# A change to a kernel

A Trainium2 kernel in Tile. Each change is traced through the code before it is run; then its result is given, and at the end why.

## The inputs

From the reference program:

~~~python
D_MODEL = 1024
BATCH = 1
SEQ = 256
DEPTH = 2
HEAD_DIM = 64
GDN_WIDTH = 3 * D_MODEL // 8
CONV_WIDTH = D_MODEL // 4
FOX_WIDTH = D_MODEL - GDN_WIDTH - CONV_WIDTH
MIX_WIDTH = GDN_WIDTH + CONV_WIDTH + FOX_WIDTH
GDN_HEADS = GDN_WIDTH // HEAD_DIM
FOX_HEADS = FOX_WIDTH // HEAD_DIM
GDN_SHORT_CONV = 4
GDN_CHUNK = 64
CONV_KERNEL = 31
FOX_BLOCK = 128
FFN_DENSE = ((8 * D_MODEL // 3 + 127) // 128) * 128
N_EXPERTS = 8
TOP_K = 2
FFN_EXPERT = 7 * D_MODEL // 2
MOE_BLOCK = 128
N_DENSE = (DEPTH + 1) // 2
N_MOE = DEPTH // 2
DEEPNORM_ALPHA = (2 * DEPTH) ** 0.25
DEEPNORM_BETA = (8 * DEPTH) ** -0.25
LN_EPS = 1e-5
NORM_EPS = 1e-6
IN_SIZES = (GDN_WIDTH, GDN_WIDTH, GDN_WIDTH, GDN_HEADS, GDN_HEADS, GDN_WIDTH,
            2 * CONV_WIDTH,
            FOX_WIDTH, FOX_WIDTH, FOX_WIDTH, FOX_HEADS)
IN_COLS = sum(IN_SIZES)
CHUNK = 64
WINDOW = 128
WIN_CHUNKS = WINDOW // CHUNK
BAND = (WIN_CHUNKS + 1) * CHUNK
ATTN_WIDTH = D_MODEL // 2
LRU_WIDTH = D_MODEL
def setup_inputs(seed=0):
    out = dict(first_inputs(seed))
    for name, value in second_inputs(seed + 1).items():
        if name != "x":
            out[name + "_2"] = value
    return out
def setup_inputs(seed=0):
    import zlib
    import numpy as np
    out = dict(_drawn_inputs(seed))
    spreads = {}
    factors = {'gdn_norm_w': 3.478,
     'cnv_dw_b': 3.565,
     'cnv_ln_g': 3.551,
     'cnv_ln_b': 7.442,
     'gate_bias_2': 3.543,
     'attn_sinks_2': 23.894,
     'lru_ba_2': 8.0,
     'lru_bx_2': 4.388,
     'mem_norm_2': 8.0,
     'conv_b_2': 2.873,
     'ffn2_norm_2': 4.315}
    for name, (base, spread) in spreads.items():
        noise = np.random.default_rng([zlib.crc32(name.encode()), seed]).standard_normal(out[name].shape)
        drawn = base * np.exp(spread * noise) if base else spread * noise
        out[name] = jnp.asarray(drawn.astype(out[name].dtype))
    for name, factor in factors.items():
        out[name] = (out[name] * factor).astype(out[name].dtype)
    return out
~~~

## The kernel

This version passes the check below. Parts that the changes do not touch are left out, as marked.

~~~python
import math
from contextlib import ExitStack
import numpy as np
import concourse.bass as bass
import concourse.tile as tile
from concourse import mybir
F32 = mybir.dt.float32
F32R = mybir.dt.float32r
BF16 = mybir.dt.bfloat16
I32 = mybir.dt.int32
AF = mybir.ActivationFunctionType
ALU = mybir.AluOpType
# ... lines 13 to 16 left out
KD = 8
# ... lines 18 to 28 left out
    same = (j // 64) == (c // 64)
# ... lines 30 to 77 left out
def _cols(v):
    return np.ascontiguousarray(np.asarray(v).reshape(-1, 128).T)
def _params(inp):
    cols, rows = {}, {}
    g = lambda n: np.asarray(inp[n])
    for l in range(2):
        cols[f"mix_scale{l}"] = _cols(g("mix_scale")[l])
        cw = g("gdn_conv_w")[l]
        cols[f"gcw{l}"] = cw.reshape(4, 9, 128).transpose(2, 1, 0).reshape(128, 36)
        nw = g("gdn_norm_w")[l]
        cols[f"gnw{l}"] = np.concatenate([nw, nw])[:, None]
        cols[f"cdw{l}"] = g("cnv_dw_w")[l].reshape(31, 2, 128).transpose(2, 1, 0).reshape(128, 62)
        for n in ("cnv_dw_b", "cnv_ln_g", "cnv_ln_b", "ln_mix_g", "ln_mix_b", "ln_ffn_g", "ln_ffn_b"):
            cols[f"{n}{l}"] = _cols(g(n)[l])
        z6 = np.zeros(6, np.float32)
        rows[f"sbias{l}"] = np.concatenate([g("gdn_dt_bias")[l], z6, g("fox_f_bias")[l]])
        rows[f"alog{l}"] = np.concatenate([g("gdn_a_log")[l], z6, z6])
        for n in ("ffn1_norm", "mix_norm", "gate_bias", "conv_b", "lru_ba", "lru_bx", "lru_lambda",
                  "mem_norm", "ffn2_norm"):
            cols[f"{n}_2{l}"] = _cols(g(n + "_2")[l])
        cols[f"cw2{l}"] = g("conv_w_2")[l].reshape(4, 8, 128).transpose(2, 1, 0).reshape(128, 32)
        rows[f"sinks{l}"] = g("attn_sinks_2")[l]
    cols["final_norm"] = _cols(g("final_norm_2"))
    rows["sgn"] = np.concatenate([np.ones(6), -np.ones(12)]).astype(np.float32)
    return cols, rows
def _pack(d, axis):
    offs, arrs, o = {}, [], 0
    for k, v in d.items():
        n = v.shape[-1]
        offs[k] = (o, n)
        arrs.append(v)
        o += n
    return offs, np.ascontiguousarray(np.concatenate(arrs, axis))
_SHAPES = {
    'mix_scale': (2, 1024), 'gdn_conv_w': (2, 4, 1152), 'gdn_a_log': (2, 6), 'gdn_dt_bias': (2, 6),
    'gdn_norm_w': (2, 64), 'cnv_dw_w': (2, 31, 256), 'cnv_dw_b': (2, 256), 'cnv_ln_g': (2, 256),
    'cnv_ln_b': (2, 256), 'fox_f_bias': (2, 6), 'ln_mix_g': (2, 1024), 'ln_mix_b': (2, 1024),
    'ln_ffn_g': (2, 1024), 'ln_ffn_b': (2, 1024), 'ffn1_norm_2': (2, 1024), 'mix_norm_2': (2, 1024),
    'gate_bias_2': (2, 3072), 'attn_sinks_2': (2, 8), 'conv_w_2': (2, 4, 1024), 'conv_b_2': (2, 1024),
    'lru_ba_2': (2, 1024), 'lru_bx_2': (2, 1024), 'lru_lambda_2': (2, 1024), 'mem_norm_2': (2, 1024),
    'ffn2_norm_2': (2, 1024), 'final_norm_2': (1024,),
}
_z = {k: np.zeros(s, np.float32) for k, s in _SHAPES.items()}
_c, _r = _params(_z)
P_OFF, _pa = _pack(_c, 1)
R_OFF, _ra = _pack(_r, 0)
P_N, R_N = _pa.shape[1], _ra.shape[0]
SMALL = {
    'x': (128, KD, T), 'mem': (128, KD, T), 'cst': C_ARR.shape, 'pc': (128, P_N), 'pr': (1, R_N),
    'wrt': (128, KD, NE), 'lru': (2, 2, 128, 8, 64),
}
STREAM = {
    's1': 2 * D * 3218 + 2 * D * D + 3 * D * FF,
    'sm': NE * 3 * D * FE,
# ... lines 132 to 148 stand in the diff
    def __init__(self, tc, nc, a, ctx):
        self.tc, self.nc, self.a, self.ctx = tc, nc, a, ctx
        self.log = {s: [] for s in STREAM}
        self.pos = {s: 0 for s in STREAM}
        self.cur = None
        ep = lambda **kw: ctx.enter_context(tc.tile_pool(**kw))
        self.base = ep(name="base", bufs=1)
        self.wp = ep(name="wp", bufs=1)
        self.pm = ep(name="pm", bufs=1, space=PSUM)
        self.ph = None
        self.more, self.nraw, self.apart, self.early = 0, 0, False, []
        self.lazy, self.nlazy, self.pin, self.free = None, 0, False, 0
    def act(self, out, in_, func, bias=0.0, scale=1.0, **kw):
        if func == AF.Copy:
            return self.nc.scalar.activation(out, in_, func, scale=scale, **kw)
        return self.nc.scalar.activation(out, in_, func, bias=bias, scale=scale, **kw)
    def tt(self, out, a, b, op):
        return self.nc.vector.tensor_tensor(out=out, in0=a, in1=b, op=op)
    def ts(self, out, a, s1, op0, s2=None, op1=None):
        if op1 is None:
            return self.nc.vector.tensor_scalar(out=out, in0=a, scalar1=s1, scalar2=None, op0=op0)
        return self.nc.vector.tensor_scalar(out=out, in0=a, scalar1=s1, scalar2=s2, op0=op0, op1=op1)
    def stt(self, out, a, s, b, op0, op1):
        return self.nc.vector.scalar_tensor_tensor(out=out, in0=a, scalar=s, in1=b, op0=op0, op1=op1)
    def mm(self, out, l, r, start, stop, **kw):
        return self.nc.tensor.matmul(out, lhsT=l, rhs=r, start=start, stop=stop, skip_group_check=True, **kw)
    def mm3(self, out, lp, rp, start, stop):
        (lh, ll), (rh, rl) = lp, rp
        self.mm(out, lh, rh, start, False)
        self.mm(out, lh, rl, False, False)
        self.mm(out, ll, rh, False, stop)
    def tr(self, out, in_):
        n = in_.shape[0]
        return self.nc.tensor.transpose(out, in_, self.c("ident")[:n, :n])
    def split(self, h, l, src, scale=None):
        if scale is None:
            return (self.act(h, src, AF.Copy),
                    self.tt(l, src, h.bitcast(F32), ALU.subtract))
        return (self.act(h, src, AF.Copy, scale=scale),
                self.stt(l, src, scale, h.bitcast(F32), ALU.mult, ALU.subtract))
    def c(self, n):
        o, w = C_OFF[n]
        return self.cst[:, o:o + w]
    def p(self, n, i=None):
        o, w = P_OFF[n]
        return self.pc[:, o:o + w] if i is None else self.pc[:, o + i:o + i + 1]
    def r(self, n):
        o, w = R_OFF[n]
        return self.pr[:, o:o + w]
    def setup(self):
        nc, a = self.nc, self.a
        self.pc = self.base.tile([128, P_N], F32, name="pc")
        self.pr = self.base.tile([128, R_N], F32, name="pr")
        self.cst = self.base.tile([128, C_N], F32, name="cst")
# ... lines 203 to 225 left out
    def setup3(self):
# ... lines 227 to 229 left out
        while self.ready < 2:
# ... lines 231 to 256 left out
    def run_pieces(self, st, pieces, pre=None):
        i = 0
        while i < len(pieces):
            n, j = 0, i
            while j < len(pieces) and n + pieces[j][4] <= (FIRST if pre and not i else CH):
# ... lines 262 to 266 left out
                raw = raw or self.load_chunk(st, pieces[i:j], n)
            else:
                raw = pre
            o = 0
            while i < j:
                w, m = 0, i
                while m < j and w + pieces[m][4] <= CS:
                    w += pieces[m][4]
                    m += 1
                hi = self.wp.tile([128, CS], F32R, name="hi", tag="hi", bufs=NHL)
                lo = self.wp.tile([128, CS], F32R, name="lo", tag="lo", bufs=NHL)
                two = (self.act(hi[:, :w], raw[:, o:o + w], AF.Copy),
                       self.tt(lo[:, :w], raw[:, o:o + w], hi[:, :w].bitcast(F32), ALU.subtract))
                self.free -= 1
                if self.pin and self.free < 0:
                    for inst in two:
                        self.tc.keep_in_program_order(inst)
                o += w
                w = 0
                for q in pieces[i:m]:
                    yield q, (hi[:, w:w + q[4]], lo[:, w:w + q[4]])
                    w += q[4]
                i = m
    def preload(self, st, pieces, m):
        i = 0
        for _ in range(m):
            n, j = 0, i
            while n + pieces[j][4] <= CH:
                n += pieces[j][4]
                j += 1
            self.early.append((pieces[i:j], self.load_chunk(st, pieces[i:j], n)))
            i = j
    def raw(self):
        if self.more and self.apart:
            return self.ph.tile([128, CH], F32, name="raw2", tag="raw2", bufs=self.more)
        if self.more:
            self.nraw += 1
            if self.nraw % (RAW + self.more) == 0 or self.nraw % (RAW + self.more) > RAW:
                return self.ph.tile([128, CH], F32, name="raw2", tag="raw2", bufs=self.more)
        return self.wp.tile([128, CH], F32, name="raw", tag="raw", bufs=RAW)
    def load_chunk(self, st, pieces, n):
        off = self.pos[st]
        self.pos[st] += 128 * n
        self.log[st].append((tuple(pieces), off, n))
        raw = self.raw()
        src = self.a[st][off:off + 128 * n].rearrange("(p n) -> p n", p=128)
        self.nc.sync.dma_start(out=raw[:, :n], in_=src)
        return raw
    def bank(self, tag="mm", shape=(2, 256), dt=F32):
        return self.pm.tile([128] + list(shape), dt, name="ps_" + tag, tag=tag, bufs=PSB[tag])
    def sb(self, shape, name, dt=F32, bufs=1):
        return self.ph.tile([128] + list(shape), dt, name=name, tag=name, bufs=bufs)
    def projS(self, st, groups, K_, rhs, evict, korder=None, hook=None, pre=None):
        order = korder or list(range(K_))
        pieces = self.pieces(groups, order)
        it = self.run_pieces(st, pieces, pre)
        i0 = 0
        self.pin, self.free = self.lazy is not None, FREE
        for g in groups:
            banks = [self.bank('mm' if j < PSB['mm'] else 'fx') for j in range((len(g) + 1) // 2)]
            for n, k in enumerate(order):
                for j in range(len(g)):
                    _, lp = next(it)
                    if j == 0:
                        rp = rhs(k)
                    self.mm3(banks[j // 2][:, j % 2], lp, rp, start=(n == 0 and (j % 2 == 0)), stop=(n == K_ - 1))
            self.pin, self.lazy = False, None
            if hook:
                hook()
            for j in range(0, len(g), 2):
                n = min(2, len(g) - j)
                evict(i0 + j, n, banks[j // 2][:, :n])
            i0 += len(g)
    def pieces(self, groups, order):
        return [(n, ix, k * 128, c0, 128) for g in groups for k in order for (n, ix, c0) in g]
    def projM(self, st, name, idx, col0, w, K_, lhs, evict):
        pieces = [(name, idx, k * 128, col0, w) for k in range(K_)]
        it = self.run_pieces(st, pieces)
        banks = [self.bank(shape=(512,)) for _ in range(2)]
        for k in range(K_):
            lh, ll = lhs(k)
            _, rp = next(it)
            for t in range(2):
                s = slice(t * 128, t * 128 + 128)
                self.mm3(banks[t][:, :w], (lh[:, s], ll[:, s]), rp, start=(k == 0), stop=(k == K_ - 1))
        for t in range(2):
            evict(t, banks[t][:, :w])
    def stats(self, n, mean, late_=LATE, st=None):
        st = self.bank("st", shape=(2, 2)) if st is None else st
        keep = {}
        def mms(c, src, start, stop):
            for t in range(2):
                self.mm(st[:, t, c:c + 1], src[:, t * 128:t * 128 + 128], self.c("one"), start=start and t == 0, stop=stop)
        def add(c, z):
            late, last = c >= max(1, n - late_), c == n - 1
            whole = last and not late
            if mean:
                if c == 0:
                    keep['z'] = z
                elif late:
                    if 'z' in keep:
                        mms(0, keep.pop('z'), True, False)
                    mms(0, z, False, last)
                else:
                    acc = keep.get('za')
                    if acc is None:
                        acc = keep['za'] = self.base.tile([128, T], F32, name="sz", tag="sz", bufs=1)
                    self.tt(acc, keep['z'], z, ALU.add)
                    keep['z'] = acc
                    if whole:
                        mms(0, acc, True, True)
            if c == 0:
                keep['q'] = self.base.tile([128, T], F32, name="sq", tag="sq", bufs=1)
                self.act(keep['q'], z, AF.Square)
                return
# ... lines 382 to 392 left out
    def rstd(self, var, name, o=None):
        if o is None:
# ... lines 395 to 415 left out
    def rms_finish(self, st, n=D, out=None):
# ... lines 417 to 423 left out
        R = out[0] if out else self.small([T], "R", bufs=2)
# ... lines 425 to 428 left out
    def new_hl(self):
        h = self.base.tile([128, KD, T], F32R, name="xh", tag="xh", bufs=1)
        l = self.base.tile([128, KD, T], F32R, name="xl", tag="xl", bufs=1)
# ... lines 432 to 434 left out
    def xhl(self, k):
        while self.lazy and self.nlazy < min(KD, k + AHEAD):
            self.lazy(self.nlazy)
            self.nlazy += 1
        return self.xh[:, k], self.xl[:, k]
    def phase(self):
        return self.tc.tile_pool(name="phase", bufs=1)
    def ffn(self, st, n1, n3, n2, idx, evict, rms=None, mid=None):
# ... lines 443 to 445 left out
        def ev(i, n, ps):
            f = i // 2
            R = box.get('R')
            if R is not None:
# ... lines 450 to 457 left out
        def rhs(k):
            pair = self.xhl(k)
# ... lines 460 to 462 left out
        self.projS(st, self.up_groups(n1, n3, idx), KD, rhs, ev)
# ... lines 464 to 466 left out
        self.projS(st, groups, KF, lambda k: (h[:, k], l[:, k]), evict)
# ... lines 468 to 481 left out
    def ln_apply(self, z, b, gname, bname, hl=True, gain=None):
# ... lines 483 to 494 left out
        self.lazy, self.nlazy = chunk, 0
        self.x, self.xh, self.xl = x, h, l
        return st
    def ffn_block1(self, l):
        with self.phase() as self.ph:
            z, st, ev = self.resid_ln()
            self.ffn('s1', 'ffn_w1', 'ffn_w3', 'ffn_w2', l, ev, mid=self.mem_stats)
# ... lines 502 to 516 left out
    def softmax_T(self, segs, sink=None, scale=1.0):
        ns = len(segs)
        m = self.small([2], "fmx", bufs=4)
        sm = self.small([2], "fsum", bufs=4)
        pp = self.ph.tile([128, 2, T], F32, name="fp", tag="fp", bufs=2)
        for j, (s, n) in enumerate(segs):
            self.nc.vector.tensor_reduce(out=m[:, j:j + 1], in_=s, axis=AX.X, op=ALU.max, negate=sink is None)
        if sink is not None:
# ... lines 525 to 529 left out
        if sink is not None:
# ... lines 531 to 551 left out
    def _mixer1(self, l, first):
# ... lines 553 to 557 left out
        qkv = [self.g2("qkv") for _ in range(3)]
# ... lines 559 to 563 left out
        def ev_qkv(i0, n, ps):
            for j in range(n):
                i = i0 + j
# ... lines 567 to 570 left out
                acc = self.tmp("cacc")
                self.act(acc, ps[:, j], AF.Copy, scale=self.p(f"gcw{l}", i * 4 + 3))
                for s in (1, 2, 3):
                    self.stt(acc[:, s:], ps[:, j, :T - s], self.p(f"gcw{l}", i * 4 + 3 - s), acc[:, s:], ALU.mult, ALU.add)
                self.act(qkv[i // 3][:, i % 3], acc, AF.Silu)
        cl = cols('gb', 2) + cols('q', 9)
        pre = None
        if first:
            pre = self.load_chunk('s1', [(n, ix, 0, c0, 128) for (n, ix, c0) in cl[:6]], FIRST)
            self.load_rest()
            self.split_x()
        self.projS('s1', [cl[:6], cl[6:8], cl[8:10], cl[10:]] if first else [cl[:10], cl[10:]], KD, self.xhl, ev_qkv, hook=self.setup2, pre=pre)
        a1 = self.small([2, 18], "a1", bufs=1)
        bc = lambda r: r[:, None, :].to_broadcast([128, 2, 18])
        def ev_v(t, ps):
            self.act(fv[:, t], ps[:, :384], AF.Copy)
            self.tt(a1[:, t], ps[:, 384:402], self.r(f"sbias{l}"), ALU.add)
        self.setup3()
        self.projM('s1', 'w_in_v', l, 0, 402, KD, self.xhl, ev_v)
        self.tt(a1, a1, bc(self.r("sgn")), ALU.mult)
        le = self.small([76], "le", bufs=1)
        lr, e1 = [le[:, i:j].rearrange("p (t c) -> p t c", t=2) for i, j in ((0, 24), (24, 60))]
        self.act(e1, a1, AF.Abs)
        n = 60
        if not self.once:
            self.act(le[:, 60:], self.lam, AF.Abs)
            for i in range(2):
                self.act(self.negA[i], self.r(f"alog{i}"), AF.Exp)
            n = 76
        self.act(le[:, 24:n], le[:, 24:n], AF.Exp, scale=-1.0)
        self.ts(le[:, 24:n], le[:, 24:n], 1.0, ALU.add)
        self.ts(lr, self.gdn_squares(qkv), 1e-6, ALU.add)
        self.act(le[:, :n], le[:, :n], AF.Ln)
        self.ts(lr, lr, -0.5, ALU.mult)
        if not self.once:
            sp = self.lspt
            self.ts(sp, self.lam, -1.0, ALU.mult, 0.0, ALU.max)
            self.tt(sp, sp, le[:, 60:], ALU.add)
            self.ts(sp, sp, -4.0, ALU.mult)
            self.once = True
        self.stt(a1, a1, 0.0, e1, ALU.max, ALU.add)
        val = self.small([2, 18], "val", bufs=1)
        self.stt(val, a1, -1.0, bc(self.negA[l]), ALU.mult, ALU.mult)
        g, lnb, logf = val[:, :, 0:6], val[:, :, 6:12], val[:, :, 12:18]
        def ev_rest(i0, n, ps):
            for j in range(n):
                i = i0 + j
                if i < 2:
                    self.stt(uu[:, i], gl[:, i], 1.0, ps[:, j], ALU.add, ALU.mult)
                elif i < 5:
                    self.act(fq[:, i - 2], ps[:, j], AF.Copy, scale=0.125)
                elif i < 8:
                    self.act(fk[:, i - 5], ps[:, j], AF.Copy)
                else:
                    self.act(G[:, i - 8], ps[:, j], AF.Copy)
        self.projS('s1', [cols('ga', 2)], KD, self.xhl, ev_rest)
        conv = self.conv_taps(l, uu)
        oS = self.gdn(l, qkv, lr, g, lnb, lambda n: [next(conv, None) for _ in range(n)])
        cl = cols('fq', 3) + cols('fk', 3) + cols('gate', 3)
        self.projS('s1', [cl[i:i + 2] for i in range(0, 9, 2)], KD, self.xhl, lambda i0, n, ps: ev_rest(i0 + 2, n, ps))
        mh, ml = self.new_hl()
        self.fox(l, fq, fk, fv, logf, mh, ml)
        self.conv_norm(l, G)
        self.act(G, G, AF.Silu)
        for i in range(2):
            self.split(mh[:, 3 + i], ml[:, 3 + i], G[:, 3 + i], self.p(f"mix_scale{l}", 3 + i))
        self.gdn_out(l, oS, G, mh, ml)
        if l == 1:
            self.router_weights(l)
        z, st, ev = self.resid_ln() if l == 0 else self.resid_moe()
        order = [5, 6, 7, 3, 4, 0, 1, 2]
        groups = [[('w_out', l, c * 128) for c in range(0, 6)]] + [[('w_out', l, c * 128)] for c in range(6, 8)]
        self.projS('s1', groups, KD, lambda k: (mh[:, k], ml[:, k]), ev, korder=order)
        if l == 1:
            self.routed = self.route(z, *st)
            return
        b = self.ln_finish(st, D, 1e-5)
        self.ln_apply(z, b, f"ln_mix_g{l}", f"ln_mix_b{l}")
    def g1(self, name):
        return self.ph.tile([128, 3, 128], F32, name=name, tag="g1", bufs=6)
    def g2(self, name, shape=(3, T)):
        return self.ph.tile([128] + list(shape), F32, name=name, tag="g2", bufs=NG2)
    def rows_r(self, src, ps_rows):
        n = src.shape[2]
        rx = self.ph.tile([128, 2, 128], F32, name="rx", tag="rx", bufs=1)
        self.nc.gpsimd.memset(rx, 0.0)
        hi = rx[:, :, 0:n]
        hr = self.small([2, 12], "rxh", F32R, bufs=1)
        self.act(hr[:, :, :n], src, AF.Copy)
        self.nc.vector.tensor_copy(out=hi, in_=hr[:, :, :n].bitcast(F32))
        self.tt(rx[:, :, 32:32 + n], src, hi, ALU.subtract)
        for t in range(2):
            self.tr(ps_rows[:, t], rx[:, t])
    def gdn_squares(self, qkv):
        ss = self.bank("sm", shape=(2, 12))
        for i in range(6):
            sq = self.tmp("zq")
            self.act(sq, qkv[i // 3][:, i % 3], AF.Square)
            for t in range(2):
                self.mm(ss[:, t, 2 * i:2 * i + 2], sq[:, t * 128:t * 128 + 128], self.c("hsel"),
                        start=(i == 0 and t == 0), stop=True)
        return ss
    def gdn(self, l, qkv, lr, g, lnb, fill):
        nc = self.nc
        q, k, v = qkv
        H = lambda i, par: 2 * i + par
        gcp = self.bank("sm", shape=(2, 12))
        for t in range(2):
            self.mm(gcp[:, t, 0:6], self.c("U64"), g[:, t], start=(t == 0), stop=True)
            self.mm(gcp[:, t, 6:12], self.c("B64"), g[:, t], start=False, stop=True)
        rv = self.small([2, 12], "rv", bufs=1)
        cb, rA = rv[:, :, 0:6], rv[:, :, 6:12]
        self.tt(cb, lr[:, :, 6:12], gcp[:, :, 0:6], ALU.subtract)
        self.stt(rA, lr[:, :, 0:6], -math.log(8.0), gcp[:, :, 0:6], ALU.add, ALU.add)
        rL = self.small([2, 6], "rL", bufs=1)
        self.tt(rL, lr[:, :, 6:12], gcp[:, :, 0:6], ALU.add)
        self.tt(rL, rL, lnb, ALU.add)
        ex = self.small([2, 18], "ex", bufs=1)
        self.tt(ex[:, :, 6:12], cb, gcp[:, :, 6:12], ALU.add)
        fill(FILL[0])
        rp = self.bank("sm", shape=(2, 128))
        self.rows_r(rv, rp)
        rows = self.ph.tile([128, T], F32R, name="rows", tag="rows", bufs=1)
        self.act(rows, rp.rearrange("p t c -> p (t c)"), AF.Copy)
        def decay(kind, mask, bias):
            out = [self.g2(f"dec{t}", (2, 3, 128)) for t in range(2)]
            for i in range(3):
                pd = self.bank("sm", shape=(2, 2, 128))
                self.mm(pd.rearrange("p a t c -> p (a t) c"), self.identb,
                        self.masks[mask][:, None, :].to_broadcast([128, 4, 128]), start=True, stop=False)
                for par in range(2):
                    hh = kind * 6 + H(i, par)
                    self.mm(pd[:, par].rearrange("p t c -> p (t c)"), self.selc[:, hh:hh + 1].to_broadcast([128, 128]),
                            rows, start=False, stop=True)
                for t in range(2):
                    for par in range(2):
                        self.act(out[t][:, par, i], pd[:, par, t], AF.Exp, bias=bias[:, t, H(i, par):H(i, par) + 1])
            return out
        def gram(dec, other):
            for t in range(2):
                s = slice(t * 128, t * 128 + 128)
                for par in range(2):
                    hp = slice(par * 64, par * 64 + 64)
                    pg = self.bank("sm", shape=(3, 128))
                    for i in range(3):
                        self.mm(pg[:, i], k[hp, i, s], other[hp, i, s], start=True, stop=True)
                    self.tt(dec[t][:, par], pg, dec[t][:, par], ALU.mult)
            return dec
        L = gram(decay(0, "mL", rL), k)
        fill(FILL[1])
        self.act(ex[:, :, 0:6], rL, AF.Exp)
        self.act(ex[:, :, 6:12], ex[:, :, 6:12], AF.Exp)
        self.act(ex[:, :, 12:18], lnb, AF.Exp)
        kbe = self.g2("kbe", (2, 6, 64))
        kd = self.g2("kd", (2, 6, 64))
        vb = self.g2("vb", (2, 6, 64))
        b64 = lambda s: s[:, :, None].to_broadcast([128, 6, 64])
        for t in range(2):
            pt = self.bank("sm", shape=(3, 128))
            for i in range(3):
                self.tr(pt[:, i], k[:, i, t * 128:t * 128 + 128])
            pv = pt.rearrange("p i (a d) -> p (i a) d", a=2)
            self.tt(kbe[:, t], pv, b64(ex[:, t, 0:6]), ALU.mult)
            self.tt(kd[:, t], pv, b64(ex[:, t, 6:12]), ALU.mult)
            pt = self.bank("sm", shape=(3, 128))
            for i in range(3):
                self.tr(pt[:, i], v[:, i, t * 128:t * 128 + 128])
            self.tt(vb[:, t], pt.rearrange("p i (a d) -> p (i a) d", a=2), b64(ex[:, t, 12:18]), ALU.mult)
        six = lambda a: a.rearrange("p a i c -> p (a i) c")
        mk = lambda n: self.masks[n][:, None, :].to_broadcast([128, 6, 128])
        d16 = self.c("d16")[:, None, :].to_broadcast([128, 12, 16])
        At = [self.g2("A", (6, 128)) for _ in range(2)]
        dl = self.ph.tile([128, 12, 16], F32, name="dl", tag="dl", bufs=1)
        for t in range(2):
            self.tt(At[t], six(L[t]), mk("M_same16"), ALU.mult)
            nc.vector.tensor_reduce(out=dl[:, 6 * t:6 * t + 6], in_=At[t].rearrange("p m (r j) -> p m j r", j=16), axis=AX.X,
                                    op=ALU.add)
        self.tt(dl, d16, dl, ALU.subtract)
        xt = self.ph.tile([128, 12, 16], F32, name="xt16", tag="xt16", bufs=1)
        nc.vector.tensor_copy(out=xt, in_=d16)
        prod = self.ph.tile([128, 12 * 16], F32, name="xpr", tag="xpr", bufs=1)
        for i0 in range(0, 16, 2):
            dd = self.ph.tile([128, 2, 192], F32, name="dd", tag="dd", bufs=2)
            nc.gpsimd.tensor_tensor(out=dd, in0=dl.rearrange("p m j -> p (m j)")[:, None].to_broadcast([128, 2, 192]),
                                    in1=self.c("d16")[:, i0:i0 + 2, None].to_broadcast([128, 2, 192]), op=ALU.mult)
            pb = self.bank("sm", shape=(2, 12, 16))
            self.mm(pb.rearrange("p a m j -> p (a m j)"), self.c("B16"), dd.rearrange("p a n -> p (a n)"), start=True, stop=True)
            fill(FILL[2])
            for a in range(2):
                i = i0 + a
                if i:
                    pv = prod[:, :12 * (i + 1)].rearrange("p (m j) -> p m j", m=12)
                    self.tt(pv, pb[:, a, :, :i + 1], xt[:, :, :i + 1], ALU.mult)
                    nc.vector.tensor_reduce(out=xt[:, :, i], in_=pv, axis=AX.X, op=ALU.add)
        xc = [xt[:, 6 * t:6 * t + 6] for t in range(2)]
        X = [self.g2("X", (6, 128)) for _ in range(2)]
        XT = [self.g2("XT", (6, 128)) for _ in range(2)]
        def expand(t, n, b):
            r = 128 // b
            self.tt(XT[t].rearrange("p m (r j) -> p m r j", r=r), n[:, :, None, :].to_broadcast([128, 6, r, b]),
                    self.masks[f"M_same{b}"].rearrange("p (r j) -> p r j", r=r)[:, None].to_broadcast([128, 6, r, b]),
                    ALU.mult)
        for b in LEVELS:
            for t in range(2):
                A = At[t]
                nc.gpsimd.tensor_tensor(out=A, in0=six(L[t]), in1=mk(f"M{b}"), op=ALU.mult)
                if b == 16:
                    expand(t, xc[t], b)
                for m0 in (0, 3):
                    px = self.bank("sm", shape=(3, 128))
                    for m in range(3):
                        self.tr(px[:, m], XT[t][:, m0 + m])
                    self.act(X[t][:, m0:m0 + 3], px, AF.Copy)
                pz = self.bank("sm", shape=(6, b))
                for m in range(6):
                    self.mm(pz[:, m], A[:, m], xc[t][:, m], start=(m == 0), stop=True)
                z = self.tmp("zc", (6, b))
                self.act(z, pz, AF.Copy)
                pd = self.bank("sm", shape=(6, b))
                for m in range(6):
                    self.mm(pd[:, m], X[t][:, m], z[:, m], start=(m == 0), stop=True)
                fill(FILL[3])
                n = self.ph.tile([128, 6, 2 * b], F32, name="xc", tag=f"xc{b}", bufs=2)
                self.act(n[:, :, 0:b], xc[t], AF.Copy, scale=self.c(f"up{b}"))
                self.stt(n[:, :, b:2 * b], xc[t], self.c(f"low{b}"), pd, ALU.mult, ALU.subtract)
                xc[t] = n
                expand(t, n, 2 * b)
        aT = gram(decay(1, "mA", cb), q)
        fill(FILL[4])
        qg = self.g2("qg")
        for i in range(3):
            pe = self.bank("sm", shape=(T,))
            self.mm(pe, self.selq[:, i], rows, start=True, stop=True)
            ee = self.tmp("ee")
            self.act(ee, pe, AF.Exp)
            self.tt(qg[:, i], q[:, i], ee, ALU.mult)
        pe = self.bank("sm", shape=(3, 4))
        for i in range(3):
            for t in range(2):
                for par in range(2):
                    self.mm(pe[par * 64:par * 64 + 64, i, 2 * t:2 * t + 2],
                            g[:, t, H(i, par):H(i, par) + 1].to_broadcast([128, 64]), self.c("hsel"),
                            start=(i == 0 and t == 0), stop=True)
        eg = self.small([3, 4], "eg", bufs=1)
        self.act(eg, pe, AF.Exp)
        wT = self.g2("wT", (3, 2, 128))
        u = self.g2("u", (2, 6, 64))
        for t in range(2):
            pw = self.bank("sm", shape=(3, 128))
            pu = self.bank("sm", shape=(6, 64))
            for par in range(2):
                for i in range(3):
                    self.mm(pw[par * 64:par * 64 + 64, i], kbe[:, t, H(i, par)], XT[t][:, par * 3 + i], start=True, stop=True)
            for par in range(2):
                for i in range(3):
                    self.mm(pu[:, H(i, par)], XT[t][:, par * 3 + i], vb[:, t, H(i, par)], start=True, stop=True)
            self.act(wT[:, :, t], pw, AF.Copy)
            self.act(u[:, t], pu, AF.Copy)
        fill(31)
        vn = self.g2("vn", (2, 3, 128))
        oS = self.g2("oS", (3, T))
        uv = u.rearrange("p t (i a) d -> p t i (a d)", a=2)
        S = [None]
        for c in range(1, 4):
            s = self.g1("S")
            nc.gpsimd.memset(s, 0.0)
            S.append(s)
        for c in range(4):
            t, half = divmod(c, 2)
            hp = slice(half * 64, half * 64 + 64)
            if c == 0:
                self.act(vn[hp, t], uv[hp, t], AF.Copy)
            else:
                pv = self.bank("sm", shape=(3, 128))
                for i in range(3):
                    self.mm(pv[hp, i], wT[:, i, t, hp], S[c][:, i], start=True, stop=True)
                self.tt(vn[hp, t], uv[hp, t], pv[hp], ALU.subtract)
            if c < 3:
                p2 = self.bank("sm", shape=(3, 128))
                for i in range(3):
                    self.mm(p2[:, i], kd[hp, t, 2 * i:2 * i + 2], vn[hp, t, i], start=True, stop=True)
                for a in range(2):
                    d = slice(a * 64, a * 64 + 64)
                    if c == 0:
                        self.act(S[1][d, :, d], p2[d, :, d], AF.Copy)
                    else:
                        for i in range(3):
                            self.stt(S[c + 1][d, i, d], S[c][d, i, d], eg[d, i, c:c + 1], p2[d, i, d], ALU.mult, ALU.add)
            if half == 1:
                po = self.bank("sm", shape=(3, 128))
                for i in range(3):
                    for a in range(2):
                        self.mm(po[a * 64:a * 64 + 64, i], vn[:, t, i, a * 64:a * 64 + 64], aT[t][:, a, i],
                                start=True, stop=False)
                    for cc in (2 * t, 2 * t + 1):
                        if cc:
                            o = (cc % 2) * 64
                            self.mm(po[:, i, o:o + 64], S[cc][:, i], qg[:, i, cc * 64:cc * 64 + 64], start=False, stop=True)
                self.act(oS[:, :, t * 128:t * 128 + 128], po, AF.Copy)
        return oS
    def gdn_out(self, l, oS, G, mh, ml):
        og = self.g2("og")
        for i in range(3):
            self.stt(og[:, i], oS[:, i], self.gnm[l][:, i:i + 1], G[:, i], ALU.mult, ALU.mult)
        for t in range(2):
            s = slice(t * 128, t * 128 + 128)
            sq = self.g1("osq")
            self.act(sq, oS[:, :, s], AF.Square)
            pr = self.bank("sm", shape=(6,))
            for i in range(3):
                self.mm(pr[:, 2 * i:2 * i + 2], sq[:, i], self.c("hsel"), start=(i == 0), stop=True)
            v = self.small([6], "ov")
            self.ts(v, pr, 1.0 / 64, ALU.mult, 1e-6, ALU.add)
            r = self.small([6], "ovr")
            self.nc.gpsimd.tensor_tensor(out=r, in0=v, in1=self.c("mhalf")[:, 0:1].to_broadcast([128, 6]), op=ALU.pow)
            pb = self.bank("sm", shape=(3, 128))
# ... lines 887 to 956 left out
        sm = lambda sh, n: self.small(sh, n, bufs=1)
# ... lines 958 to 972 left out
        ps = self.bank("sm", shape=(2, NE))
# ... lines 974 to 976 left out
    def resid_moe(self):
# ... lines 978 to 980 left out
        zt = [self.g2("zt", (4, 128)) for _ in range(2)]
# ... lines 982 to 1008 left out
    def route(self, z, st, zt, pt):
# ... lines 1010 to 1040 left out
        x1 = [self.g2("x32", (4, 128)) for _ in range(2)]
# ... lines 1042 to 1088 left out
    def _moe(self, l):
# ... lines 1090 to 1111 left out
        rv = nc.values_load(cnti[0:1, 0:1], min_val=0, max_val=T,
                            skip_runtime_bounds_check_because="a count of at most 256 tokens")
# ... lines 1114 to 1121 left out
    def _experts(self, l, xth, xtl, rank, gates, sums, tile_, add):
# ... lines 1123 to 1170 left out
        def up(e, fb):
            h, lo = xg[e][:2]
            ps = {}
            for n in ('moe_w1', 'moe_w3'):
                ps[n] = self.bank(shape=(512,))
                pieces = [(n, e, k * 128, fb * 512, 512) for k in range(KD)]
                for (_, _, r, _, _), wp in self.run_pieces('sm', pieces):
# ... lines 1178 to 1184 left out
        def down(e, fb, s):
# ... lines 1186 to 1197 left out
            if last:
                for i in range(2):
                    pieces = [('moe_w2', e, fb * 512 + j * 128, i * 512, 512) for j in range(4)]
                    for (_, _, r, _, _), w in self.run_pieces('sm', pieces):
# ... lines 1202 to 1205 left out
            for (_, _, r, _, _), w in self.run_pieces('sm', pieces):
# ... lines 1207 to 1230 left out
        for e in range(NE):
            for fb in range(NB):
# ... lines 1233 to 1235 left out
                if pend is not None:
# ... lines 1237 to 1241 left out
    def u(self, tag, name, dt=F32, shape=(T,)):
        return self.ph.tile([128] + list(shape), dt, name=name, tag=tag, bufs=NU[tag])
    def ffn_block2(self, n, l, st, gain):
        with self.phase() as self.ph:
# ... lines 1246 to 1252 left out
            z, st2, h, lo, _ = box['r']
            self.x, self.xh, self.xl = z, h, lo
# ... lines 1255 to 1262 left out
    def mem_kv(self, l):
# ... lines 1264 to 1266 left out
        mh = [self.u("m", "mmh", F32R) for _ in range(KD)]
        ml = [self.u("m", "mml", F32R) for _ in range(KD)]
        done = set()
        W = 'w_mem_kv_2'
        km = [self.u("w", "km") for _ in range(4)]
        vm = [[self.u("w", "vm") for _ in range(2)] for _ in range(2)]
        def ev_k(i0, n, ps):
            for j in range(n):
                self.tt(km[i0 + j], ps[:, j], R, ALU.mult)
# ... lines 1276 to 1284 left out
        self.projS('s2', [[(W, l, i * 128) for i in range(4)]], KD, pr, ev_k)
# ... lines 1286 to 1290 left out
    def _mixer2(self, l, st):
# ... lines 1292 to 1298 left out
        gi = [self.u("m", "gi") for _ in range(KD)]
        def lru_in(i0, n, ps):
            for j in range(n):
                self.tt(gi[i0 + j], ps[:, j], R, ALU.mult)
        cl = cols('xr', KD)
        self.projS('s2', [cl[:6], cl[6:]], KD, self.xhl, lru_in)
        lw = self.lru_load(l)
        aa = [self.u("w", "aa") for _ in range(KD)]
# ... lines 1307 to 1324 left out
        yr = [self.u("br", "yr") for _ in range(KD)]
        cl = cols('yr', KD)
        def ev_y(i0, n, ps):
            for j in range(n):
                self.tt(yr[i0 + j], ps[:, j], R, ALU.mult)
        step = iter(range(KD))
        self.projS('s2', [cl[i:i + 2] for i in range(0, KD, 2)], KD, self.xhl, ev_y,
                   hook=lambda: [lru(next(step)) for _ in range(2)])
        qs = [self.u("w", "qs") for _ in range(4)]
        kT = self.u("w", "k2")
        vt = self.u("w", "v2", shape=(2, 128))
        def ev_q(i0, n, ps):
            for j in range(n):
                i = i0 + j
# ... lines 1339 to 1342 left out
        cl = cols('q', 5)
        self.projS('s2', [cl[0:2], cl[2:4], cl[4:5]], KD, self.xhl, ev_q)
        self.projM('s2', W, l, o['v'], 128, KD, self.xhl, lambda t, ps: self.act(vt[:, t], ps, AF.Copy, scale=r[:, t:t + 1]))
        oh = [self.u("br", "oh", F32R) for _ in range(4)]
        ol = [self.u("br", "ol", F32R) for _ in range(4)]
# ... lines 1348 to 1375 left out
        lh = [self.u("br", "lh", F32R) for _ in range(KD)]
        ll = [self.u("br", "ll", F32R) for _ in range(KD)]
# ... lines 1378 to 1380 left out
        cl = cols('cq', 4)
        cq = [self.u("w", "cq") for _ in range(4)]
        def ev_c(i0, n, ps):
            for j in range(n):
                self.tt(cq[i0 + j], ps[:, j], R, ALU.mult)
        self.projS('s2', [cl[0:2], cl[2:4]], KD, self.xhl, ev_c)
        km, vm = self.mem_kv(l)
        mh = [self.u("br", "mah", F32R) for _ in range(4)]
        ml = [self.u("br", "mal", F32R) for _ in range(4)]
# ... lines 1390 to 1409 left out
        gh = [self.u("m", "gh", F32R) for _ in range(KD)]
        gl = [self.u("m", "gl", F32R) for _ in range(KD)]
        def merge(c):
            br = (('w_attn_out_2', 4, oh, ol), ('w_mem_out_2', 4, mh, ml), ('w_lru_out_2', 8, lh, ll))
            first = None
            for b, (n, K_, h_, l_) in zip((0, 2, 1), br):
# ... lines 1416 to 1418 left out
                self.projS('s2', [[(n, l, c * 128)]], K_, lambda k: (h_[k], l_[k]), ev)
                if first is None:
# ... lines 1421 to 1425 left out
        for c in range(NG):
            self.projS('s2', gcol(c), KD, self.xhl, ev_g(c))
        for c in range(KD):
            merge(c)
            if c + NG < KD:
                self.projS('s2', gcol(c + NG), KD, self.xhl, ev_g(c + NG))
        z, st2, h, lo, ev = self.resid_rms(1.0, f"ffn2_norm_2{l}")
        groups = [[('w_out_2', l, c * 128) for c in range(0, 4)]] + [[('w_out_2', l, c * 128)] for c in range(4, 8)]
        self.projS('s2', groups, KD, lambda k: (gh[k], gl[k]), ev)
        self.x, self.xh, self.xl = z, h, lo
# ... lines 1436 to 1441 left out
    def split_x(self, gain=None):
        self.xh, self.xl = self.new_hl()
        for c in range(KD):
            self.split(self.xh[:, c], self.xl[:, c], self.x[:, c], self.p(gain, c) if gain else None)
# ... lines 1446 to 1450 left out
    def final(self, st, out):
        R, _ = self.rms_finish(st)
# ... lines 1453 to 1456 left out
    def lru_load(self, l):
        nc = self.nc
        w = [self.u("m", "lruw", shape=(2, 128)) for _ in range(KD)]
        for t in w:
            nc.gpsimd.memset(t, 0.0)
        for j in range(2):
            for i0 in (0, 4):
                c = self.u("br", "lruc", shape=(4, 64))
                nc.sync.dma_start(out=c, in_=self.a['lru'][l, j, :, i0:i0 + 4])
                for i in range(4):
                    for a in range(2):
                        s = slice(a * 64, a * 64 + 64)
                        nc.gpsimd.tensor_copy(out=w[i0 + i][s, j, s], in_=c[s, i])
# ... lines 1470 to 1545 left out
~~~

## The check

Each version is built for the chip and then run in the instruction-level simulator with its race detector on. The run must end, and the outputs must be finite and agree with the reference within bounds. A version can fail by a data race, a semaphore race, a deadlock, NaN or inf, wrong values, a read of memory that it has not written, or a refusal by the build. The simulator fills memory that was never written with NaN and refuses most reads of bytes that still belong to an earlier tile. Tile gives a tile its slot at its first write; tiles of one tag take their slots in the order in which the code first writes them, while other ready work may be reordered; a deadlock over slots is found when the kernel is built.

## Change 1, to the kernel above

~~~diff
--- before.py
+++ after.py
@@ -132,17 +132,17 @@
     's2': 2 * (D * 6400 + 512 * D + D * D + 512 * D + D * D + D * D + 6 * D * FF),
 }
 RAW = 4
-NG2 = 12
+NG2 = 11
 CS = 1024
 FIRST = 768
-NHL = 4
+NHL = 3
 LATE = 1
 MORE = 2
 AHEAD = 2
 FREE = 1
 PRE = 4
 FILL = (10, 21, 0, 0, 0)
-NU = {'br': 32, 'm': 16, 'w': 18}
+NU = {'br': 30, 'm': 16, 'w': 18}
 PSB = {'mm': 3, 'sm': 2, 'fx': 2, 'st': 1}
 QPERM = [0, 4, 1, 5, 2, 6, 3, 7]
 class K:
~~~

### Trace

1. The hunk edits three constants, nothing else.
 - `NG2 = 12` becomes 11: slots of the phase tag "g2", 768 F32 per partition each.
 - `NHL = 4` becomes 3: slots of "hi" and of "lo", 1024 F32R each.
 - `'br': 32` becomes 30: slots of tag "br" through `u()`, T = 256 elements each. No PSUM tag, index or operand changes.

2. Space only shrinks: 3072 bytes from "g2", two times 4096 from "hi" and "lo", 2 × 1024 from "br". A lack of room cannot come from this change.

3. NHL. In `run_pieces`, one `hi` and one `lo` tile cover up to 1024 columns, and their pieces are yielded before the next pair is written. For a six-wide group a tile holds 8 pieces of 128. Trip 0 writes slot 0, trip 1 slot 1, trip 2 slot 2, and trip 3 needs the release of trip 0's pair. Does a consumer hold an older pair while asking for a fourth? `projS` takes `_, lp = next(it)` and issues `mm3` on it at once; `projM` takes `_, rp = next(it)` and uses it inside that trip. No list of old pairs is kept there, so trip 3 waits only on matmuls already issued before it. The expert bodies at 1178 to 1205 are left out, though their loops also consume one `wp` or `w` at a time. On the printed consumers, three slots cost overlap only.

4. NG2. In `gdn`, the tiles written in order are q, k, v, then L0, L1, `kbe`, `kd`, `vb`, A0, A1. v ends at its transposes. Before the level loop, q, k, both L, the three products and both A are live: nine. Trip b = 16, t = 0 writes XT0 and X0, making 11; t = 1 writes XT1, making 12 before X1. Can XT1 find a slot among 11? q and k are read by `aT = gram(decay(1, "mA", cb), q)` after the loop, `kbe`, `kd` and `vb` later still, and both A remain needed: A1 by `self.mm(pz[:, m], A[:, m], ...)`, and A0 only if a second level exists.

5. That count must be set against the passing 12. If `LEVELS` has a second trip, A0, L0 and X0 stay live through t = 1 and the count reaches 13, above the old constant. `LEVELS` and its values are left out, so the printed lines do not settle this. If there is one trip, L0, A0 and X0 can end with t = 0, which brings the peak below 12. The "g2" reduction is therefore suspicious but stays open, and the verdict does not rest on it.

6. Tag "br" in `_mixer2`. The code creates `lruc` (four in `lru_load`), `yr` (8), `oh` and `ol` (4 + 4), `lh` and `ll` (8 + 8), `mh` and `ml` (4 + 4). Which are live together? The tuple `br = (('w_attn_out_2', 4, oh, ol), ('w_mem_out_2', 4, mh, ml), ('w_lru_out_2', 8, lh, ll))` is used by every `merge(c)`, c = 0 to 7, with `K_` 4, 4 and 8, and the rhs `(h_[k], l_[k])` touches each entry. So 8 + 8 + 16 = 32 tiles must all hold data from merge 0 until merge 7. This equals the old constant exactly, even with `lruc` and `yr` fully released.

7. With 30 slots, at most 30 of the 32 are placed. The last two to be first written wait for a release of another member. Their writes are in left-out lines, but whichever two they are, the set is the same.

8. Could the scheduler escape by running all of one branch early, say the attention products of c = 0 to 7, so that `oh` is freed before `ml` is written? Each `merge(c)` calls `projS` separately per branch, and each call writes its own "hi" and "lo" tiles. Code order is attention 0, memory 0, LRU 0, then attention 1 and so on up to 7. First writes within a tag keep that order. Memory 0's pair cannot be released until its matmuls read `mh` and `ml`; with three pairs, attention 7 is far beyond reach, since many later pairs would be needed first. LRU 0 is held likewise if the unplaced tiles are its own. The escape is closed by `hi = self.wp.tile([128, CS], F32R, name="hi", tag="hi", bufs=NHL)`.

9. The cycle: an unplaced tile's write waits for a release; every release of the other 30 waits for merge 7; merge 7 waits, through the pair slots, for merge 0; merge 0 reads the unplaced tile. Nothing is overwritten, because slot allocation waits, so stale data or a race does not precede it.

10. Ranking: the "br" cycle holds on every schedule and is met when the kernel is built. The "g2" doubt, if real, would also be a slot wait and so the same class. "hi" and "lo" raise no fault in the printed consumers. The forecast is a slot deadlock found by the build.

Verdict before the run: it deadlocks (chance of passing: 3 in 100).

### Result

The version deadlocked.

~~~text
DeadlockException: Deadlock detected!
Tile X_942 (needed by I-983, InstActivation from kernel.py::163) is waiting for a slot of tag 'g2' of pool 'phase' (bufs=11); all of that tag's slots are held by A_868, A_869, XT_943, XT_944, X_941, dec1_753, kbe_843, kd_844, qkv_73, qkv_74, vb_845.
Tile ps_sm_989 (needed by I-990, InstMatmult from kernel.py::174) is waiting for a slot of tag 'sm' of pool 'pm' (bufs=2); all of that tag's slots are held by ps_sm_979, ps_sm_984.
Tile hi_1965 (needed by I-1967, InstActivation from kernel.py::163) is waiting for a slot of tag 'hi' (without tag= or offset=, a tile's tag is its name) of pool 'wp' (bufs=3); all of that tag's slots are held by hi_1879, hi_1907, hi_1937.
Tile raw_2275 (needed by I-2276, InstDMACopy from kernel.py::313) is waiting for a slot of tag 'raw' (without tag= or offset=, a tile's tag is its name) of pool 'wp' (bufs=4); all of that tag's slots are held by raw_1935, raw_2023, raw_2129, raw_2205.
If the tiles on a line above must be live at the same time, raise bufs= for their tag or give some of them another tag.
  line 1539, in kernel: k = _build(nc, _tile.TileContext, lambda k, out: k.run(out))
  line 1529, in _build: with tc_cls(nc) as tc:
~~~

## Trying a fix

The first line counts 11 "g2" tiles: `A_868`, `A_869`, `XT_943`, `XT_944`, `X_941`, `dec1_753`, `kbe_843`, `kd_844`, `vb_845` and two `qkv`. `X_942` is X[1], written by the copy of the first transposes of t = 1. It cannot free A[1] or L[1], because `ps_sm_989`, the bank for A[1]'s products, waits behind that copy. `dec0` is absent while A[0] and X[0] stay: likely a second level exists and its ready Pool product for t = 0 ran early, ending L[0]; step 5 missed this. The need is 12, so `NG2 = 11` is the fault. The "hi" and "raw" waits come later in the code. Restoring 12 cures every such place. Steps 6 to 9 already show the same slip at `'br': 30`: 32 branch tiles stay live through the merges.

~~~diff
--- before.py
+++ after.py
@@ -133,5 +133,5 @@
 }
 RAW = 4
-NG2 = 11
+NG2 = 12
 CS = 1024
 FIRST = 768
@@ -143,5 +143,5 @@
 PRE = 4
 FILL = (10, 21, 0, 0, 0)
-NU = {'br': 30, 'm': 16, 'w': 18}
+NU = {'br': 32, 'm': 16, 'w': 18}
 PSB = {'mm': 3, 'sm': 2, 'fx': 2, 'st': 1}
 QPERM = [0, 4, 1, 5, 2, 6, 3, 7]
~~~

Twelve "g2" slots admit X[1], and 32 "br" slots hold `oh`, `ol`, `mh`, `ml`, `lh` and `ll` together. `NHL = 3` stays, so the change still saves 8192 bytes per partition, and both restored sizes fitted before. The remaining risk is three "hi" and "lo" pairs in the left-out expert loops; the printed consumers use each pair before asking for the next, so a pass is likely. Chance of passing: 93 in 100.

The patched version passed the check.

The pass confirms that 12 "g2" and 32 "br" slots with `NHL = 3` build and run; the patched version was not run on a chip. It cures the reported fault and gives up the "g2" and "br" savings, keeping that of "hi" and "lo". No run tested `'br': 30` with `NG2 = 12`, so the need for 32 rests on the count. The second level and the early Pool product are inferred from the held list, since `LEVELS` is left out.

## Why change 1 failed

By the deadlock message, a tile waits until a slot of its tag is free. Before the change twelve slots let the second `X` be written beside the eleven tiles still held, so its copies could run and empty the banks that the next products needed. A product of a second level is ready on Pool, which likely lets L0 go before that write; no other tile on the list can go the same way.

On a chip. The build stops while the instructions are being ordered, so no program exists and nothing reaches a chip.

The trace in hindsight. The forecast was right, but by another cause: the trace rested on `br`, a tag the message never names. The reported shortage is the one that step 4 counted towards and step 5 left open because `LEVELS` is not printed.

Step 5 is false in "the count reaches 13, above the old constant": with a second level it is 12, because L0 can be released before X1 is written, as the held list without it shows. Step 4's "making 12 before X1" counts L0 in the same way: XT1 has its slot among the eleven.

Step 10 is false in ranking the `br` cycle first: `g2` in `_mixer1` stops first. The result settles the `g2` doubt as real.

The `br` sum of step 6, 8 + 8 + 16 = 32, recounts correctly; whether 30 slots deadlock was not run. The patched version has `'br': 32` and keeps `NHL = 3`, which bears out step 3: three pairs are enough.

To carry over. When a slot count is cut, list the tiles of that tag live at the fullest first write, counting out any whose last reader can be scheduled earlier, and finish that count for the earliest phase before ranking a later tag.
